# A change to a kernel

A Trainium2 kernel in raw Bass. Each change is traced through the code before it is run; then its result is given, and at the end why.

## The inputs

From the reference program:

~~~python
D_MODEL = 1024
BATCH = 1
SEQ = 256
DEPTH = 1
GDN_HEADS = 8
GDN_DK = 128
GDN_DV = 128
GDN_CONV = 4
GDN_CHUNK = 64
DIL_PATTERN = ((128, 1), (512, 4), (2048, 16))
DIL_HEADS_PER_GROUP = 4
DIL_HD = 128
DIL_BLOCK = 128
N_EXPERTS = 64
TOP_K = 8
N_GROUPS = 8
TOPK_GROUPS = 4
D_EXPERT = 256
D_SHARED = 256
ROUTE_SCALE = 2.5
MOE_TOKEN_BLOCK = 512
EPS = 1e-6
GDN_QK_W = GDN_HEADS * GDN_DK
GDN_V_W = GDN_HEADS * GDN_DV
N_DIL_GROUPS = len(DIL_PATTERN)
DIL_HEADS = N_DIL_GROUPS * DIL_HEADS_PER_GROUP
DIL_W = DIL_HEADS * DIL_HD
DIL_OUT_W = DIL_HEADS_PER_GROUP * DIL_HD
SPLIT_WIDTHS = (GDN_QK_W, GDN_QK_W, GDN_V_W, GDN_V_W, GDN_HEADS, GDN_HEADS,
                DIL_W, DIL_W, DIL_W, D_MODEL, D_MODEL)
IN_W = sum(SPLIT_WIDTHS)
SPLIT_OFFSETS = tuple(sum(SPLIT_WIDTHS[:i + 1]) for i in range(len(SPLIT_WIDTHS) - 1))
DEPTH_2 = 2
N_MIXERS = 2
N_META = 16
N_HEADS = 8
HEAD_DIM = D_MODEL // (2 * N_HEADS)
V_DIM = 2 * HEAD_DIM
CONV_WIDTH = 3
CONV_GROUPS = 8
def setup_inputs(seed=0):
    out = dict(first_inputs(seed))
    for name, value in second_inputs(seed + 1).items():
        if name != "x":
            out[name + "_2"] = value
    return out
def setup_inputs(seed=0):
    import zlib
    import numpy as np
    out = dict(_drawn_inputs(seed))
    spreads = {}
    factors = {'dil_q_norm_g': 3.562, 'dil_k_norm_g': 3.084}
    for name, (base, spread) in spreads.items():
        noise = np.random.default_rng([zlib.crc32(name.encode()), seed]).standard_normal(out[name].shape)
        drawn = base * np.exp(spread * noise) if base else spread * noise
        out[name] = __import__('jax').numpy.asarray(drawn.astype(out[name].dtype))
    for name, factor in factors.items():
        out[name] = (out[name] * factor).astype(out[name].dtype)
    return out
~~~

## The kernel

This version passes the check below. Parts that the changes do not touch are left out, as marked.

~~~python
from contextlib import ExitStack
import concourse.bass as bass
import numpy as np
from concourse import mybir
ALU = mybir.AluOpType
ACT = mybir.ActivationFunctionType
AX = mybir.AxisListType
F32 = mybir.dt.float32
F32R = mybir.dt.float32r
P = 128
D = 1024
KB = 8
T = 256
META = 16
L = T + META
NH = 8
NSLOT = 4
NG = 3
NE = 64
DFF = 4096
EPS = 1e-6
BIG = 1e30
LAM0 = 0.2
RAW = 4
SMALL = [("c", 8), ("b_ada", 48), ("g_mix", 8), ("g_ffn", 8), ("conv", 96), ("gdn_g", 1),
         ("dq_g", 1), ("dk_g", 1), ("norm2", 64), ("conv2", 24), ("subln", 1),
         ("a_log", 8), ("dt", 8), ("rbias", 64)]
LEVELS = [1, 2, 4, 8, 16, 32, 64]
CONST = {"cn": [("ident", 128), ("ones", 128), ("tri", 128), ("eps", 1)],
# ... lines 30 to 32 left out
def columns(table):
    at, out = 0, {}
    for name, n in table:
        out[name] = (at, n)
        at += n
    return out, at
# ... lines 39 to 42 left out
    def low(a, b, s):
        return (a // (2 * s) == b // (2 * s)) & (a // s % 2 == 1) & (b // s % 2 == 0)
    def dil(q, k, g):
        dist = q - k
        ok = (dist >= 0) & ((dist <= 128) if g == 0 else (dist % (4 if g == 1 else 16) == 0))
        return np.where(ok, 0.0, -BIG)
    def away(q0, nk):
        dist = (i + q0) - np.arange(nk)[None, :]
        return np.where(dist >= 0, -dist, -BIG)
# ... lines 52 to 58 left out
class Tok:
    def __init__(self, q, n):
        self.q, self.n, self.used = q, n, False
class Queue:
    def __init__(self, name, sem):
        self.name, self.sem, self.ops = name, sem, []
    def add(self, fn, waits):
        t = Tok(self, len(self.ops))
        for w in waits:
            if w is not None:
                w.used = True
        self.ops.append((fn, [w for w in waits if w is not None], t))
        return t
    def number(self):
        n = 0
        for _, _, t in self.ops:
            if t.used and t.q is self:
                n += 1
            t.value = n
# ... lines 78 to 92 left out
class DmaLine:
    def __init__(self, sem):
        self.sem, self.count = sem, 0
    def start(self, queue, out, in_, waits):
        self.count += 16
        t = Tok(self, self.count)
        t.value = self.count
        queue.add(lambda e: e.dma_start(out, in_).then_inc(self.sem, 16), waits)
        return t
class Buf:
    def __init__(self, ap):
        self.ap, self._free, self.held = ap, [], False
    def __getitem__(self, k):
        return self.ap[k]
    @property
    def free(self):
        return self._free
    @free.setter
    def free(self, toks):
        self._free, self.held = list(toks), False
class Ring:
    def __init__(self, aps):
        self.bufs, self.n = [Buf(a) for a in aps], 0
    def take(self):
        for _ in self.bufs:
            b = self.bufs[self.n % len(self.bufs)]
            self.n += 1
            if not b.held:
                b.held = True
                return b
        raise AssertionError("every buffer is held")
def stream_plan():
# ... lines 125 to 131 left out
    before = None
    for e in [NE] + list(range(NE)):
        out += [("w_eg", e), ("w_eu", e)]
        if before is not None:
            out.append(("w_ed", before))
        before = e
# ... lines 138 to 146 left out
def weave(mains, side, num, den):
    n = 0
    mains = list(mains)
    while mains:
        for g in list(mains):
            if next(g, mains) is mains:
                mains.remove(g)
                continue
            n += num
            while n >= den:
                n -= den
                next(side, None)
def drain(g):
    for _ in g:
        pass
def program(nc, ins, out):
# ... lines 163 to 165 left out
    with ctx:
        def sb(name, cols, dt=F32, scope=ctx):
            return scope.enter_context(nc.sbuf_tensor(name, [P, cols], dt))
        def sbr(name, cols, scope=ctx):
            return sb(name + "_h", cols, F32R, scope)[:, :], sb(name + "_l", cols, F32R, scope)[:, :]
        def sem(name):
            return ctx.enter_context(nc.semaphore(name))
        pe, act, dve, pool, sp = (Queue(n, sem("s_" + n)) for n in ("pe", "act", "dve", "pool", "sp"))
        psum = [ctx.enter_context(nc.psum_tensor(f"ps{i}", [P, 512], F32)) for i in range(8)]
        raw = sb("wraw", RAW * 2048)
        sm_t = sb("sm", nsm)
        cn_t = sb("cn", ncn)
        R = sb("R", KB * L)[:, :].rearrange("p (k t) -> p k t", k=KB)
        HH, HL = (a.rearrange("p (k t) -> p k t", k=KB) for a in sbr("H", KB * L))
        YR = sbr("Y", KB * L)
        wpair = [sbr(f"w{i}", 2048) for i in range(2)]
        def sm(name, a=0, n=None):
            o, w = SM[name]
            return sm_t[:, o + a:o + a + (w - a if n is None else n)]
        def cn(name, a=0, n=None):
            o, w = CN[name]
            return cn_t[:, o + a:o + a + (w - a if n is None else n)]
        ident, ones = cn("ident"), cn("ones")
        def fetch(name, scope, waits):
            table, total = columns(CONST[name])
            t_ = sb("k" + name, total, scope=scope)
            def get(n):
                o, w = table[n]
                return t_[:, o:o + w]
            get.tok = DmaLine(sem("s_" + name)).start(sp, t_[:, :], ins[name], waits)
            return get
        def fetch_all(name, cols, scope, waits):
            t_ = sb("k" + name, cols, scope=scope)[:, :]
            return t_, DmaLine(sem("s_" + name)).start(sp, t_, ins[name], waits)
        misc = [DmaLine(sem(f"s_m{i}")) for i in range(4)]
        t_sm = misc[1].start(act, sm_t[:, :], ins["small"], [])
        t_x = misc[2].start(act, R, ins["x"], [])
        t_cn = misc[0].start(act, cn_t[:, :], ins["cn"], [])
        plan = stream_plan()
        lines = [DmaLine(sem(f"s_w{i}")) for i in range(RAW)]
        raws = [Buf(raw[:, i * 2048:(i + 1) * 2048]) for i in range(RAW)]
        state = {"at": 0, "loaded": 0, "split": 0, "pairs": 0, "eager": False}
        units = {}
        def source(name, n):
            if n == NE and name in ("w_eg", "w_eu", "w_ed"):
                return ins[{"w_eg": "w_sg", "w_eu": "w_su", "w_ed": "w_sd"}[name]]
            return ins[name][n]
        class Unit:
            pass
        def f32(ap):
            return ap.bitcast(F32)
        def weights(*key):
            n = state["at"]
            assert plan[n] == key, (plan[n], key)
            state["at"] += 1
            while state["loaded"] < min(len(plan), n + RAW):
                m = state["loaded"]
                b = raws[m % RAW]
# ... lines 224 to 232 left out
        def split_next():
            while state["split"] < state["loaded"]:
                if plan[state["split"]][0] != "w_ada":
                    u = units[state["split"]]
                    i = state["pairs"] % 2
                    free = pair_free[i]
                    u.i, (u.h, u.l) = i, wpair[i]
                    a, b, c = (x.rearrange("p (k m n) -> p m k n", k=KB, m=2) for x in (u.h, u.l, u.raw.ap))
                    todo = [m for m in range(2) if u.part[m] is None and free[m] is not None]
                    if len(todo) == 2:
                        th = copy(act, u.h, u.raw.ap, [u.tok] + free[0] + free[1])
                        u.part = [tt(dve, u.l, u.raw.ap, f32(u.h), ALU.subtract, [th] + free[0] + free[1])] * 2
                    else:
                        for m in todo:
                            th = copy(act, a[:, m], c[:, m], [u.tok] + free[m])
                            u.part[m] = tt(dve, b[:, m], c[:, m], f32(a[:, m]), ALU.subtract, [th] + free[m])
                    for m in todo:
                        free[m] = None
                    if None in u.part:
                        return
                    u.split = u.part[1]
                    u.raw.free = [u.split]
                    state["pairs"] += 1
                state["split"] += 1
        def half_used(u, t):
            if not state["eager"]:
                return
            u.half = True
            pair_free[u.i][0] = [t]
            split_next()
        def used(m, u, t):
            half_used(u, t) if m == 0 else used_up(u, t)
        def used_up(u, t):
            if hasattr(u, "i"):
                pair_free[u.i][1] = [t]
                if not u.half:
                    pair_free[u.i][0] = [t]
                if state["eager"]:
                    split_next()
            else:
                u.raw.free = [t]
        def block_of(u, k, c0, n=P, parts=KB):
            w = 2048 // parts
            return u.h[:, k * w + c0:k * w + c0 + n], u.l[:, k * w + c0:k * w + c0 + n]
        def mm(out_ap, pairs, waits, start=True, stop=True, skip=False):
            def f(e):
                n = len(pairs)
                for i, (a, b) in enumerate(pairs):
                    r = e.matmul(out_ap, a, b, start=start and i == 0, stop=stop and i == n - 1,
                                 skip_group_check=skip)
                return r
            return pe.add(f, waits)
        def mm3(out_ap, pairs, waits, start=True, stop=True, skip=False):
            ab = []
            for (ah, al), (bh, bl) in pairs:
                ab += [(ah, bh), (ah, bl), (al, bh)]
            return mm(out_ap, ab, waits, start, stop, skip)
        def two(pair, *idx):
            return pair[0][idx], pair[1][idx]
        def tr(out_ap, in_ap, waits, n=P):
            return pe.add(lambda e: e.transpose(out_ap, in_ap, cn_t[0:n, CN["ident"][0]:CN["ident"][0] + n]), waits)
        def actf(o, i, func, waits, **kw):
            return act.add(lambda e: e.activation(o, i, func, **kw), waits)
        def tt(q, o, a, b, op, waits):
            return q.add(lambda e: e.tensor_tensor(o, a, b, op), waits)
        def ts(q, o, a, s1, s2, op0, op1, waits):
            if s2 is None:
                return q.add(lambda e: e.tensor_scalar(o, a, s1, None, op0), waits)
            return q.add(lambda e: e.tensor_scalar(o, a, s1, s2, op0, op1), waits)
        def stt(o, a, s, b, op0, op1, waits):
            return dve.add(lambda e: e.scalar_tensor_tensor(out=o, in0=a, scalar=s, in1=b, op0=op0, op1=op1), waits)
        def copy(q, o, a, waits):
            if q is act:
                return actf(o, a, ACT.Copy, waits)
            return q.add(lambda e: e.tensor_copy(o, a), waits)
        def recip(o, a, waits):
            return dve.add(lambda e: e.reciprocal(o, a), waits)
        def memset(q, o, v, waits):
            return q.add(lambda e: e.memset(o, v), waits)
        def rmax(o, a, ax, waits):
            return dve.add(lambda e: e.tensor_reduce(o, a, ax, ALU.max), waits)
        banks = Ring([p[:, :] for p in psum])
        eps = cn("eps")
        s1r = Ring([sb(f"st{i}", 512)[:, :] for i in range(4)])
        def rstd(src, n, scale, waits):
            b = s1r.take()
            t1 = actf(b[:, 0:n], src, ACT.Sqrt, list(waits) + b.free + [t_cn], bias=eps, scale=scale)
            t2 = recip(b[:, 0:n], b[:, 0:n], [t1])
            return b, t1, t2
        class Rstd:
            def __init__(self, sq, nt, scale, waits):
                self.sv, self.bk, self.nt = str_.take(), banks.take(), nt
                for i in range(nt):
                    self.sq = mm(self.bk[:, i:i + 1], [(sq[:, i * P:(i + 1) * P], ones[:, 0:1])], list(waits) + self.bk.free)
                r_ = self.sv[:, 0:nt]
                self.t1 = actf(r_, self.bk[:, 0:nt], ACT.Sqrt, [self.sq, t_cn] + self.sv.free, bias=eps, scale=scale)
                self.t2 = recip(r_, r_, [self.t1])
            def spread(self):
                for i in range(self.nt):
                    t = mm(self.bk[:, i * P:(i + 1) * P], [(self.sv[:, i:i + 1].to_broadcast([P, P]), ident)], [self.t1, self.t2])
                self.sv.free = [t]
                return self.bk, t
        def split(oh, ol, src, waits, low=pool):
            th = copy(act, oh, src, waits)
            return tt(low, ol, src, f32(oh), ALU.subtract, [th] + list(waits))
        sqr = Ring([sb(f"sq{i}", 512)[:, :] for i in range(3)])
        tfr = Ring([sb(f"tf{i}", 512)[:, :] for i in range(3)])
        class Stats:
            def __init__(self, n, lag=0):
                self.bk, self.n, self.k, self.lag = banks.take(), n, 0, lag
                self.squares = []
            def sum_up(self, lag):
                while len(self.squares) > lag:
                    k, s, t = self.squares.pop(0)
                    self.t = mm(self.bk[:, 0:self.n], [(ones, s[:, 0:self.n])], [t, t_cn] + self.bk.free, start=k == 0, stop=k == KB - 1)
                    s.free = [self.t]
            def add(self, a, tok):
                s, n, k = sqr.take(), self.n, self.k
                w = [tok] + s.free
                if k % 3 == 0:
                    t = actf(s[:, 0:n], a, ACT.Square, w)
                else:
                    t = tt(pool if k % 3 == 2 else dve, s[:, 0:n], a, a, ALU.mult, w)
                self.squares.append((k, s, t))
                self.sum_up(self.lag)
                self.k += 1
            def done(self):
                assert self.k == KB
                self.sum_up(0)
                rs, ta, tb = rstd(self.bk[:, 0:self.n], self.n, 1.0 / D, [self.t])
                self.bk.free = [ta]
                return rs, tb
        def scaled(x, c0, rs, t_src, gcol, put, t_g=None):
            n = L - c0
            rs, tb = rs
            out_t = []
            for k in range(KB):
                f = tfr.take()
                t = stt(f[:, 0:n], x[:, k, c0:L], gcol(k), rs[:, 0:n], ALU.mult, ALU.mult, [tb, t_g, t_src[k]] + f.free)
                r, f.free = put(k, f[:, 0:n], t)
                out_t.append(r)
            rs.free = [t]
            return out_t
        def to_h(c0, rs, t_src, gcol, shift=None, t_g=None):
            def put(k, f, t):
                h, l = HH[:, k, c0:L], HL[:, k, c0:L]
                if shift is not None:
                    t = ts(dve, f, f, shift(k), None, ALU.add, None, [t])
                th = copy(act, h, f, [t])
                tl = tt(pool, l, f, f32(h), ALU.subtract, [th])
                return tl, [tl]
            return scaled(R, c0, rs, t_src, gcol, put, t_g)
        csl = sb("csl", 8)
        mod = sb("mod", 48)
        s1g = sb("s1g", 8)
        gb = sb("gb", 160)
        lm = sb("lm", 8)
        str_ = Ring([sb(f"sms{i}", 8)[:, :] for i in range(6)])
        sd, sg = ExitStack(), ExitStack()
        qkvz = [Buf(sb(f"qkvz{i}", 2048, scope=sd if i < 2 else sg)[:, :].rearrange("p (b t) -> p b t", b=8)) for i in range(4)]
        wb_ = sbr("wb", 128, sg)
        wb, t_wb = fetch_all("w_ba", 128, sg, [])
        t_cs = actf(csl[:, :], sm("c"), ACT.Silu, [t_sm])
        def ada(n, bk, at):
            w = weights("w_ada", n)
            if n < 8:
                ta = ts(dve, w.k[:, 0, :], w.k[:, 0, :], csl[:, 0:1], None, ALU.mult, None, [w.tok, t_cs])
                for k in range(1, 6):
# ... lines 401 to 403 left out
                for m in range(2):
                    t = mm(bk[:, at + m:at + m + 1], [(w.k[:, k, m * P:(m + 1) * P], ones[:, 0:1]) for k in (6, 7, 5)],
                           [ta, tb, t_cn] + bk.free)
            else:
                for m in range(2):
                    t = mm(bk[:, at + m:at + m + 1], [(w.k[:, k, m * P:(m + 1) * P], csl[:, k:k + 1]) for k in range(KB)],
                           [w.tok, t_cs] + bk.free)
            used_up(w, t)
            if n < 8:
                return t
            t2 = tt(dve, mod[:, 2 * n:2 * n + 2], bk[:, at:at + 2], sm("b_ada", 2 * n, 2), ALU.add, [t, t_sm])
            return t2
        st = Stats(T)
        for k in range(KB):
            st.add(R[:, k, META:L], t_x)
        rs0 = st.done()
        bk = banks.take()
        for n in range(8):
            t_mod1 = ada(n, bk, 2 * n)
        t_mod1 = tt(dve, mod[:, 0:16], bk[:, 0:16], sm("b_ada", 0, 16), ALU.add, [t_mod1, t_sm])
        bk.free = [t_mod1]
# ... lines 425 to 427 left out
        HX = (HH[:, :, META:L], HL[:, :, META:L])
        def proj(w, m, o, waits, x=HX, tx=None, k0=0, k1=KB):
            for k in range(k0, k1):
                t = mm3(o, [(block_of(w, k, m * P), two(x, slice(None), k, slice(None)))],
                        [w.part[m], tx[k] if tx else None] + (list(waits) if k == 0 else []), start=k == 0, stop=k == KB - 1)
            return t
        def unit2(key, waits, x=HX, tx=None):
            w = weights(*key)
            bk = banks.take()
            for m in range(2):
                for k in (0, 4):
                    t = proj(w, m, bk[:, m * T:(m + 1) * T], bk.free if m == 0 else [], x=x, tx=tx, k0=k, k1=k + 4)
                    if (m, k) == (0, 4):
                        half_used(w, t)
                    if (m, k) != (1, 4):
                        yield None
            used_up(w, t)
            yield bk, t
        GA, GB = qkvz[0].ap, qkvz[1].ap
        cg = fetch("cg", sg, [])
        conv = sm("conv").rearrange("p (b j) -> p b j", b=24)
        def project_pair(p, S):
            B = qkvz[p]
            S["B"] = B.ap
            for j in range(4):
                for r in unit2(("w_in", 4 * j + p), [], tx=t_h):
                    if r is None:
                        yield
                bk, t = r
# ... lines 457 to 460 left out
                if j == 3:
                    t2 = actf(ys, bk.ap.rearrange("p (m t) -> p m t", m=2), ACT.Silu, [t] + B.free)
                    bk.free = [t2]
                    S["z"] = t2
                else:
                    for m in range(2):
                        b = 8 * j + 2 * p + m
# ... lines 468 to 484 left out
            for j in range(2):
                ys = B[:, 2 * j:2 * j + 2, :]
                b, t = rs[j].spread()
                t = stt(ys, ys, float(P) ** -0.5 if j == 0 else 1.0, b.ap.rearrange("p (m t) -> p m t", m=2), ALU.mult, ALU.mult, [t])
                b.free = [t]
                S["qk"[j]] = t
# ... lines 491 to 498 left out
        YH = tuple(a[:, 0:2048].rearrange("p (h t) -> p h t", h=8) for a in YR)
        t_y = [None] * 8
        def bc4(x):
            return x.unsqueeze(1).to_broadcast([P, 4, P])
        def b4(bank):
            return bank.ap.rearrange("p (m j) -> p m j", m=4)
        def delta(p, S0):
            B = S0["B"]
            def cols(b, i):
                return B[:, b, i * P:(i + 1) * P]
# ... lines 509 to 523 left out
            UO, PB, QK = A, X, D2
            for n, (m, i) in enumerate(mats):
                h = 2 * p + m
                t = ts(dve, X[:, n, :], gbk[:, n * P:(n + 1) * P], gc[:, i, h:h + 1], None, ALU.subtract, None,
                       [t_gb, t_gc] + X.free)
            t1 = tt(pool, A[:, :, :], X[:, :, :], bc4(cg("pm1")), ALU.add, [t, cg.tok] + A.free)
            t2 = tt(dve, D2[:, :, :], X[:, :, :], bc4(cg("pm2")), ALU.subtract, [t, cg.tok] + D2.free)
            t1 = actf(A[:, :, :], A[:, :, :], ACT.Exp, [t1], scale=-1.0)
            t2 = actf(D2[:, :, :], D2[:, :, :], ACT.Exp, [t2])
            t_x = actf(X[:, :, :], b4(gbk), ACT.Exp, [t1, t2, t])
            gbk.free = [t, t_x]
            t3 = tt(dve, A[:, :, :], b4(kk), A[:, :, :], ALU.mult, [t1, t_kk])
            kk.free = [t3]
            for n, (m, i) in enumerate(mats):
                h = 2 * p + m
                t3b = ts(dve, A[:, n, :], A[:, n, :], beta[:, i, h:h + 1], None, ALU.mult, None, [t3, t_beta])
            yield
            qk = banks.take()
            for n, (m, i) in enumerate(mats):
                t_qk = mm(qk[:, n * P:(n + 1) * P], [(k_(m, i), q_(m, i))], [tq, tk] + qk.free)
            t_qkd = tt(dve, QK[:, :, :], b4(qk), D2[:, :, :], ALU.mult, [t_qk, t2])
            qk.free = [t_qkd]
            yield
            atb = banks.take()
            for n in range(4):
                t4 = tr(atb[:, n * P:(n + 1) * P], A[:, n, :], [t3b] + atb.free)
            t5 = copy(act, AT[:, :, :], b4(atb), [t4] + AT.free)
            atb.free = [t5]
            t6 = tt(pool, M[:, :, :], A[:, :, :], bc4(cg("lo1")), ALU.mult, [t3b] + M.free)
            t_m = tt(pool, M[:, :, :], bc4(ident), M[:, :, :], ALU.subtract, [t6])
            t7 = tt(dve, N[:, :, :], AT[:, :, :], bc4(cg("up1")), ALU.mult, [t5] + N.free)
            t_n = tt(dve, N[:, :, :], bc4(ident), N[:, :, :], ALU.subtract, [t7])
            t_uo = tt(pool, UO[:, :, :], AT[:, :, :], bc4(cg("up2")), ALU.mult, [t5, t4, t6])
            yield
            tt_ = {}
            for m in range(2):
# ... lines 560 to 568 left out
                tb.free = [e2]
                e3 = tt(pool, w_["qd"].ap, q_(m, 1), X[:, 2 * m + 1, :], ALU.mult, [t_x, tq] + w_["qd"].free)
                tt_[m] = [e0, e1, e2, e3]
            t_pb = [tt_[1][3]]
# ... lines 573 to 597 left out
            A.free = AT.free = M.free = X.free = [t_n, t_m, t_uo]
            def small(dst, lhs, rhs, waits, lfree, q=act):
                bu = banks.take()
                a = mm(bu[:, 0:P], [(lhs, rhs)], list(waits) + bu.free)
                c = copy(q, dst.ap, bu[:, 0:P], [a] + dst.free)
                bu.free = [c]
                for f in lfree:
                    f.free = [a]
                return a, c
# ... lines 607 to 660 left out
        def gate(first, G, tg, war):
            for u in range(4):
                for r in unit2(("w_in", first + u), [], tx=t_h):
                    if r is None:
                        yield
                bk, t = r
                c = actf(G[:, 2 * u:2 * u + 2, :], bk.ap.rearrange("p (m t) -> p m t", m=2), ACT.Sigmoid, [t] + war)
                bk.free = [c]
                tg[u] = c
                yield
# ... lines 671 to 719 left out
        def more_pairs():
            yield from project_pair(2, Ss[2])
            yield from project_pair(3, Ss[3])
        def both_gates():
            yield from gate(34, GA, t_ga, qkvz[0].free)
            yield from gate(38, GB, t_gb_, qkvz[1].free)
# ... lines 726 to 752 left out
                def norm(rs=rs, ys=ys, u=u, c=c):
                    bs, f2 = rs.spread()
                    t = stt(ys, ys, sm("dq_g" if u < 6 else "dk_g"), bs.ap.rearrange("p (m t) -> p m t", m=2), ALU.mult, ALU.mult, [f2, c])
                    bs.free = [t]
                    t_qd[2 * u] = t_qd[2 * u + 1] = t
# ... lines 758 to 762 left out
        YB = tuple(a.rearrange("p (h t) -> p h t", h=4) for a in sbr("YB", 1024, se))
        sf = ExitStack()
        QD = sb("QD", 6144, scope=sf)[:, :].rearrange("p (b t) -> p b t", b=24)
        VD = sb("VD", 3072, scope=sf)[:, :].rearrange("p (t n) -> p t n", t=2)
# ... lines 767 to 787 left out
        def dil_attention(s):
            if True:
                yb = banks.take()
                for i in range(2):
# ... lines 792 to 794 left out
                    for g in range(NG):
                        h = g * NSLOT + s
                        o_ = (b2 if i and g == 2 else b1)
                        c0 = 0 if (i and g == 2) else g * nk
                        t = mm(o_[:, c0:c0 + nk], [(QD[:, h, i * P:(i + 1) * P], QD[:, 12 + h, 0:nk])],
                               [t_qd[h], t_qd[12 + h]] + o_.free)
                    pb = pr.take()
                    sc = float(P) ** -0.5
                    dmk = cd("dm1") if i else cd("dm0")
                    if i:
                        ta = stt(pb[:, 0:512], b1[:, 0:512], sc, dmk[:, 0:512], ALU.mult, ALU.add, [t, cd.tok] + pb.free)
                        tb = stt(pb[:, 512:768], b2[:, 0:256], sc, dmk[:, 512:768], ALU.mult, ALU.add, [t])
                        b1.free, b2.free = [ta], [tb]
                        n = 768
                    else:
                        tb = stt(pb[:, 0:384], b1[:, 0:384], sc, dmk, ALU.mult, ALU.add, [t, cd.tok] + pb.free)
                        b1.free = [tb]
# ... lines 812 to 822 left out
                    for j0 in range(0, nb, 4):
                        bt = banks.take()
                        j1 = min(nb, j0 + 4)
                        for j in range(j0, j1):
                            tx = tr(bt[:, (j - j0) * P:(j - j0 + 1) * P], pb[:, j * P:(j + 1) * P], [t] + bt.free)
                        c1 = copy(act, pt[:, j0 * P:j1 * P], bt[:, 0:(j1 - j0) * P], [tx] + pt.free)
                        bt.free = [c1]
                    pb.free = [tx]
# ... lines 831 to 838 left out
                    pt.free = [t]
                c = copy(act, YB[0][:, s, :], yb[:, 0:T], [t] + over)
                c = tt(dve, YB[1][:, s, :], yb[:, 0:T], f32(YB[0][:, s, :]), ALU.subtract, [c])
                yb.free = [c]
# ... lines 843 to 845 left out
        def up_gdn():
            for u in range(4):
                for r in unit2(("w_up_gdn", u), [], x=YH, tx=t_y):
                    if r is None:
                        yield
                bk, t = r
# ... lines 852 to 858 left out
        def project_set(o):
            yield from project_dil([o, o + 2, o + 4, o + 6, o + 8, o + 10])
            yield from project_v([o, o + 2, o + 4])
# ... lines 862 to 870 left out
        for u in range(2):
            w = weights("w_up_dil", u)
            for v in range(2):
                bk = banks.take()
                for m in range(2):
                    t = mm3(bk[:, m * T:(m + 1) * T],
                            [(block_of(w, k, (2 * v + m) * P, parts=4), two(YB, slice(None), k, slice(None))) for k in range(4)],
                            [w.split] + t_yb + bk.free)
                j = 4 * u + 2 * v
                b, a = GB[:, j:j + 2, :], GA[:, j:j + 2, :]
                c = tt(dve, b, b, bk.ap.rearrange("p (m t) -> p m t", m=2), ALU.mult, [t, t_gb_[j // 2]])
                bk.free = [c]
                c = tt(pool, b, b, a, ALU.add, [c, t_ga[j // 2]])
                t_mg[j] = t_mg[j + 1] = split(YH[0][:, j:j + 2, :], YH[1][:, j:j + 2, :], b, [c] + over2)
            used_up(w, t)
        t_r = [None] * KB
        st = Stats(T)
        for u in range(4):
            for r in unit2(("w_out", u), [], x=YH, tx=t_mg):
# ... lines 890 to 896 left out
            for m in range(2):
                st.add(R[:, 2 * u + m, META:L], t_r[2 * u + m])
        se.close()
        sd.close()
        t = ts(dve, s1g[:, :], mod[:, 32:40], 1.0, None, ALU.add, None, [t_mod2])
        t_s2 = tt(dve, s1g[:, :], s1g[:, :], sm("g_ffn"), ALU.mult, [t])
        t_h2 = to_h(META, st.done(), t_r, lambda k: s1g[:, k:k + 1], shift=lambda k: mod[:, 24 + k:25 + k], t_g=t_s2)
        sx = ExitStack()
        rt = sb("rt", 704, scope=sx)
# ... lines 906 to 914 left out
        CT = sb("CT", T, scope=sx)[:, :]
        wr_ = sbr("wr", 512, sx)
        wr, t_wr = fetch_all("w_r", 512, sx, [t_r[7]])
        t_wr = split(wr_[0], wr_[1], wr, [t_wr, t_r[7]])
        acc = banks.bufs[0:4]
        mb = Ring([])
        mb.bufs = banks.bufs[4:8]
        for b in acc:
            assert not b.held
        t_ct = None
        def route():
            nonlocal t_ct
            bk = mb.take()
            t = mm3(bk[0:64, 0:T], [((wr_[0][:, 64 * k:64 * k + 64], wr_[1][:, 64 * k:64 * k + 64]), two(HX, slice(None), k, slice(None)))
                                    for k in range(KB)], t_h2 + [t_wr] + bk.free)
            t = copy(act, CT[0:64, :], bk[0:64, 0:T], [t, t_r[7]])
            bk.free = [t]
            yield
            bk = mb.take()
            for i in range(2):
                t = tr(bk[:, i * 64:(i + 1) * 64], CT[0:64, i * P:(i + 1) * P], [t] + bk.free, n=64)
# ... lines 936 to 950 left out
            t1 = tt(dve, mk4, sel.rearrange("p t (g e) -> p t g e", g=8), gmb, ALU.mult, [t])
            t2 = ts(dve, gm, gm, -1.0, BIG, ALU.add, ALU.mult, [t1])
            t = tt(dve, mk4, mk4, gmb, ALU.add, [t2])
            for i in range(2):
                tl = dve.add(lambda e, i=i: e.max(m8[:, i, :], mk[:, i, :]), [t])
# ... lines 956 to 963 left out
            yield
            bk = mb.take()
            for i in range(2):
                t = tr(bk[0:64, i * P:(i + 1) * P], cmb[:, i, :], [t_c] + bk.free)
            t_ct = copy(dve, CT[0:64, :], bk[0:64, 0:T], [t])
            bk.free = [t_ct]
            yield
        afr = Ring([sb(f"af{i}", 512, scope=sx)[:, :] for i in range(2)])
        arr = [sbr(f"ar{i}", 512, sx) for i in range(2)]
        arr_free = [[], []]
        cbs = Ring([sb(f"cb{i}", 256, scope=sx)[:, :] for i in range(2)])
        def down(e, i, ta):
            w = weights("w_ed", e)
            ah, al = arr[i]
            tj = [None] * KB
            for j in range(KB):
                bi = j // 2
                t = mm3(acc[bi][:, (j % 2) * T:(j % 2 + 1) * T],
                        [(block_of(w, f, j * P, parts=2), (ah[:, f * T:(f + 1) * T], al[:, f * T:(f + 1) * T])) for f in range(2)],
                        [ta, w.split] + acc[bi].free, start=(e == NE and j % 2 == 0), stop=(e == NE - 1), skip=True)
                tj[j] = t
            used_up(w, t)
            arr_free[i] = [t]
            return tj
        state["eager"] = True
        prev = None
        router = route()
        next(router)
        for e in [NE] + list(range(NE)):
            bg, bu = mb.take(), mb.take()
            w = weights("w_eg", e)
            for f in range(2):
                tg = proj(w, f, bg[:, f * T:(f + 1) * T], bg.free, tx=t_h2)
            used_up(w, tg)
            if e in (NE, 0):
                next(router)
            w = weights("w_eu", e)
            if e < NE:
                bc, cb = mb.take(), cbs.take()
                tcb = mm(bc[:, 0:T], [(cn_t[0:64, CN["ident"][0] + e:CN["ident"][0] + e + 1].to_broadcast([64, P]), CT[0:64, :])],
                         [t_ct] + bc.free)
                tcc = copy(act, cb[:, 0:T], bc[:, 0:T], [tcb] + cb.free)
                bc.free = [tcc]
            for f in range(2):
                tu = proj(w, f, bu[:, f * T:(f + 1) * T], bu.free, tx=t_h2)
            used_up(w, tu)
            a = afr.take()
            t1 = actf(a.ap, bg[:, :], ACT.Silu, [tg] + a.free)
            bg.free = [t1]
            if prev is not None:
                down(*prev)
            a3 = a.ap.rearrange("p (f t) -> p f t", f=2)
            if e < NE:
                t1 = tt(pool, a3, a3, cb[:, 0:T].unsqueeze(1).to_broadcast([P, 2, T]), ALU.mult, [t1, tcc])
                cb.free = [t1]
            t2 = tt(dve, a.ap, a.ap, bu[:, :], ALU.mult, [t1, tu])
            bu.free = [t2]
            i = e % 2 if e < NE else 1
            t3 = split(arr[i][0], arr[i][1], a.ap, [t2] + arr_free[i])
            a.free = [t3]
            prev = (e, i, t3)
        t_acc = down(*prev)
        t_acc = [t_acc[j | 1] for j in range(KB)]
        for j in range(KB):
            t_r[j] = stt(R[:, j, META:L], acc[j // 2][:, (j % 2) * T:(j % 2 + 1) * T], mod[:, 40 + j:41 + j], R[:, j, META:L],
                         ALU.mult, ALU.add, [t_acc[j]])
            acc[j // 2].free = [t_r[j]]
        st = Stats(L)
        for j in range(KB):
            st.add(R[:, j, :], t_r[j])
        t_acc = t_acc[KB - 1]
        sx.close()
        n2 = sm("norm2").rearrange("p (i k) -> p i k", i=8)
        s2 = ExitStack()
        MT = sb("MT", KB * L, scope=s2)[:, :].rearrange("p (b t) -> p b t", b=KB)
        HF = (HH, HL)
        OT = tuple(a.rearrange("p (b t) -> p b t", b=KB) for a in YR)
        QT = [(0, 16), (16, 128), (144, 128)]
        def one(bk):
            return bk[:, 0:L]
        def add_mix(rs, t_src, gi, c0, st=None):
            def put(k, f, t):
                t = tt(pool, R[:, k, c0:L], R[:, k, c0:L], f, ALU.add, [t])
                if st is not None:
                    st.add(R[:, k, c0:L], t)
                return t, [t]
            return scaled(MT, c0, rs, t_src, lambda k: n2[:, gi, k:k + 1], put)
        def mixer_out(layer, tx):
            toks = []
            sm_ = Stats(L, 1)
            for u in range(4):
                w = weights("w_out2", 4 * layer + u)
                for m in range(2):
                    bk = banks.take()
                    t = proj(w, m, one(bk), bk.free, x=OT, tx=tx)
                    used(m, w, t)
                    c = copy(act if m else dve, MT[:, 2 * u + m, :], one(bk), [t])
                    bk.free = [c]
                    toks.append(c)
                    sm_.add(MT[:, 2 * u + m, :], c)
            st_ = Stats(L)
            return add_mix(sm_.done(), toks, 4 * layer + 1, 0, st_), st_
        def mlp(layer, tr_, rs, c0):
            th = to_h(0, rs, tr_, lambda k: n2[:, 4 * layer + 2, k:k + 1])
            n = L - c0
            sc_ = ExitStack()
            X2 = tuple(a.rearrange("p (b t) -> p b t", b=32) for a in sbr(f"X{layer}", 32 * L, sc_))
            toks = []
            for u in range(16):
                w = weights("w_up2", 16 * layer + u)
                for m in range(2):
                    bk = banks.take()
                    t = proj(w, m, bk[:, 0:n], bk.free, x=(HH[:, :, c0:L], HL[:, :, c0:L]), tx=th)
                    used(m, w, t)
                    b = 2 * u + m
                    f = tfr.take()
                    c = actf(f[:, 0:n], bk[:, 0:n], ACT.Relu, [t] + f.free)
                    c2 = tt(dve, f[:, 0:n], f[:, 0:n], bk[:, 0:n], ALU.mult, [c])
                    bk.free = [c2]
                    c3 = split(X2[0][:, b, c0:L], X2[1][:, b, c0:L], f[:, 0:n], [c2])
                    f.free = [c3]
                    toks.append(c3)
            dt_ = []
            sm_ = Stats(n, 2)
            for g in range(4):
                bks = [banks.take(), banks.take()]
                for kc in range(4):
                    w = weights("w_down2", 16 * layer + 4 * g + kc)
                    for m in range(2):
                        for k in range(KB):
                            t = mm3(bks[m][:, 0:n], [(block_of(w, k, m * P), two(X2, slice(None), 8 * kc + k, slice(c0, L)))],
                                    [w.split, toks[8 * kc + k]] + bks[m].free, start=kc == 0 and k == 0, stop=kc == 3 and k == KB - 1)
                    used_up(w, t)
                for m in range(2):
                    c = copy(act if m else dve, MT[:, 2 * g + m, c0:L], bks[m][:, 0:n], [t])
                    bks[m].free = [c]
                    dt_.append(c)
                    sm_.add(MT[:, 2 * g + m, c0:L], c)
            sc_.close()
            st_ = None if layer else Stats(L)
            return add_mix(sm_.done(), dt_, 4 * layer + 3, c0, st_), st_
        t_hh = to_h(0, st.done(), t_r, lambda k: n2[:, 0, k:k + 1])
        sa = ExitStack()
        lam_, t_l = fetch_all("lam", 256, sa, [t_acc])
        s = sqr.take()
        sv_ = s[:, 0:128].rearrange("p (a d) -> p a d", a=2)
        lv2 = lam_.rearrange("p (a b d) -> p a b d", a=2, b=2)
        t = tt(dve, sv_, lv2[:, :, 0, :], lv2[:, :, 1, :], ALU.mult, [t_l] + s.free)
        t = dve.add(lambda e: e.tensor_reduce(lm[:, 0:2], sv_, AX.X, ALU.add), [t])
        s.free = [t]
        t = actf(lm[:, 0:2], lm[:, 0:2], ACT.Exp, [t])
        t = tt(dve, lm[:, 2:3], lm[:, 0:1], lm[:, 1:2], ALU.subtract, [t])
        t_lam = ts(dve, lm[:, 2:3], lm[:, 2:3], LAM0, None, ALU.add, None, [t])
        t_sub = ts(dve, lm[:, 3:4], sm("subln"), 1.0 - LAM0, None, ALU.mult, None, [t_sm])
        QK2 = sb("QK2", 16 * L, scope=sa)[:, :].rearrange("p (b t) -> p b t", b=16)
        VV = sb("VV", 3072, scope=sa)[:, :].rearrange("p (t n) -> p t n", t=3)
        ps_ = Ring([sb(f"pp{i}", 544, scope=sa)[:, :].rearrange("p (c k) -> p c k", c=2) for i in range(3)])
        at_ = Ring([sb(f"at{i}", 384, scope=sa)[:, :].rearrange("p (j q) -> p j q", j=3) for i in range(2)])
        t_over = t_acc
        t_vz = memset(pool, VV[:, 0, :], 0.0, [t_over, t_r[7]])
        for b in at_.bufs:
            b.free = [memset(pool, b[:, 0, :], 0.0, [t_over, t_r[7]])]
        for b in ps_.bufs:
            b.free = [t_over, t_r[7], t3]
        c2 = fetch("c2", sa, [t_over, t_r[7], t3])
        tqk = [None] * 16
        t_vv = [None] * 4
        t_ot = [None] * NH
        def project_heads(p):
            for j in range(2):
                w = weights("w_in2", 4 * j + p)
                for m in range(2):
                    bk = banks.take()
                    for k in (0, 4):
                        t = proj(w, m, one(bk), bk.free, x=HF, tx=t_hh, k0=k, k1=k + 4)
                        if k == 0:
                            yield
                    used(m, w, t)
                    b = 8 * j + 2 * p + m
                    c = actf(QK2[:, b, :], one(bk), ACT.Copy, [t, t_over, t3], scale=1.0 if j else 0.125)
                    bk.free = [c]
                    tqk[b] = c
                    yield
            w = weights("w_in2", 8 + p)
            for i, (q0, nq) in enumerate(QT):
                bk = banks.take()
                for k in range(KB):
                    t = mm3(bk[:, 0:256], [(two(HF, slice(None), k, slice(q0, q0 + P)), block_of(w, k, 0, 256))],
                            [w.split, t_hh[k]] + bk.free, start=k == 0, stop=k == KB - 1)
                if i == 2:
                    used_up(w, t)
                c = copy(dve, VV[0:nq, i, p * 256:(p + 1) * 256], bk[0:nq, 0:256], [t, t_vz])
                bk.free = [c]
                yield
            t_vv[p] = c
        def attend(h):
            p = h // 2
            if True:
                slope = 2.0 ** (-(h + 1))
                ob = banks.take()
                for i, (q0, nq) in enumerate(QT):
# ... lines 1165 to 1189 left out
                    at = at_.take()
                    c1 = copy(act, at[0:16, 0, 0:nq], bt[0:16, 0:nq], [tx] + at.free)
                    if i:
                        c1 = copy(act, at[:, 1:i + 1, 0:nq], bt[:, P:(i + 1) * P].rearrange("p (j q) -> p j q", j=i), [tx])
                    bt.free = [c1]
                    pb.free = [tx]
# ... lines 1196 to 1199 left out
                f = tfr.take()
                c = copy(act, f[:, 0:L], one(ob), [t] + f.free)
                ob.free = [c]
                s = sqr.take()
                d = tt(pool, s[:, 0:L], f[:, 0:L], f[:, 0:L], ALU.mult, [c] + s.free)
                yield
                bs = banks.take()
# ... lines 1207 to 1211 left out
                rs.free = [t]
                t_ot[h] = split(OT[0][:, h, :], OT[1][:, h, :], f[:, 0:L], [t])
                f.free = [t_ot[h]]
                yield
        state["eager"] = False
        drain(project_heads(0))
        for p in range(4):
            side = project_heads(p + 1) if p < 3 else iter(())
            weave([attend(2 * p), attend(2 * p + 1)], side, 2, 3)
            drain(side)
        state["eager"] = True
        tr_, st = mixer_out(0, t_ot)
        sa.close()
        tr_, st = mlp(0, tr_, st.done(), 0)
        t_hh = to_h(0, st.done(), tr_, lambda k: n2[:, 4, k:k + 1])
        sa = ExitStack()
        BCU = sb("BCU", 24 * L, scope=sa)[:, :].rearrange("p (b t) -> p b t", b=24)
# ... lines 1229 to 1231 left out
        for p in range(4):
            tb_ = {}
            for j in range(3):
                w = weights("w_in2", 12 + 4 * j + p)
                for m in range(2):
                    bk = banks.take()
                    t = proj(w, m, one(bk), bk.free, x=HF, tx=t_hh)
                    used(m, w, t)
                    c = copy(act, BCU[:, 8 * j + 2 * p + m, :], one(bk), [t, tr_[7]])
                    bk.free = [c]
                    tb_[j, m] = c
            for m in range(2):
                k = 2 * p + m
                u_ = BCU[:, 16 + k, :]
                y_ = yv.take()
                t = tt(pool, u_, u_, BCU[:, 8 + k, :], ALU.mult, [tb_[1, m], tb_[2, m]])
                t = ts(dve, y_.ap, u_, cv[:, k, 2:3], None, ALU.mult, None, [t] + y_.free)
                for j in (1, 2):
                    t = stt(y_[:, j:L], u_[:, 0:L - j], cv[:, k, 2 - j:3 - j], y_[:, j:L], ALU.mult, ALU.add, [t])
                t = tt(pool, y_.ap, y_.ap, BCU[:, k, :], ALU.mult, [t, tb_[0, m]])
                t_ot[k] = split(OT[0][:, k, :], OT[1][:, k, :], y_.ap, [t])
                y_.free = [t_ot[k]]
        tr_, st = mixer_out(1, t_ot)
        sa.close()
        tr_, _ = mlp(1, tr_, st.done(), META)
        t_out = misc[3].start(sp, out, R[:, :, META:L], tr_)
        s2.close()
        for q in (pe, act, dve, pool, sp):
            q.number()
        block = ctx.enter_context(nc.Block())
        @block.tensor
        def _(e):
            pe.emit(e)
        @block.scalar
        def _(e):
            act.emit(e)
        @block.vector
        def _(e):
            dve.emit(e)
        @block.gpsimd
        def _(e):
            pool.emit(e)
        @block.sync
        def _(e):
            sp.emit(e)
            e.wait_ge(t_out.q.sem, t_out.value)
def tile_weights(w, cols=256):
    K, N = w.shape
    return np.ascontiguousarray(w.reshape(K // P, P, N // cols, cols).transpose(2, 1, 0, 3)).reshape(N // cols, P, -1)
def by_feature(v):
    v = np.asarray(v)
    return v.reshape(-1, P).T
def kernel(**inputs):
# ... lines 1285 to 1331 left out
    ins = {k[3:]: nc.dram_tensor(k, v.shape, F32, kind="ExternalInput").ap() for k, v in arrays.items()}
    out = nc.dram_tensor("out_0", (P, KB, T), F32, kind="ExternalOutput").ap()
# ... lines 1334 to 1338 left out
~~~

## The check

Each version is built for the chip and then run in the instruction-level simulator with its race detector on. The run must end, and the outputs must be finite and agree with the reference within bounds. A version can fail by a data race, a semaphore race, a deadlock, NaN or inf, wrong values, a read of memory that it has not written, or a refusal by the build. The simulator fills memory that was never written with NaN and refuses most reads of bytes that still belong to an earlier tile. The race detector takes semaphore waits and drains, with what follows from them, as order. Queue order serves between TensorE's matmuls and transposes, except in the row-tile case below; on another engine it does not order a compute instruction's write after an earlier compute instruction's read, whatever the distance. It also counts as data races, when nothing orders them, two engines on one PSUM bank and 32-partition quadrant, reads included; two matmuls from different row tiles of one tiling mode into one bank and quadrant; and two Pool instructions in which different Q7 cores both read or both write the same 16 partitions, the cores being counted from each operand's start partition. A wait on an engine's compute instruction covers its earlier compute instructions. Most reads of SBUF or PSUM bytes last written under another tensor's name are refused, padding included.

## Change 1, to the kernel above

~~~diff
--- before.py
+++ after.py
@@ -338,8 +338,8 @@
         sqr = Ring([sb(f"sq{i}", 512)[:, :] for i in range(3)])
         tfr = Ring([sb(f"tf{i}", 512)[:, :] for i in range(3)])
         class Stats:
-            def __init__(self, n, lag=0):
-                self.bk, self.n, self.k, self.lag = banks.take(), n, 0, lag
+            def __init__(self, n, lag=0, by=(act, dve, pool), bank=None):
+                self.bk, self.n, self.k, self.lag, self.by = bank or banks.take(), n, 0, lag, by
                 self.squares = []
             def sum_up(self, lag):
                 while len(self.squares) > lag:
@@ -349,10 +349,11 @@
             def add(self, a, tok):
                 s, n, k = sqr.take(), self.n, self.k
                 w = [tok] + s.free
-                if k % 3 == 0:
+                q = self.by[k % len(self.by)]
+                if q is act:
                     t = actf(s[:, 0:n], a, ACT.Square, w)
                 else:
-                    t = tt(pool if k % 3 == 2 else dve, s[:, 0:n], a, a, ALU.mult, w)
+                    t = tt(q, s[:, 0:n], a, a, ALU.mult, w)
                 self.squares.append((k, s, t))
                 self.sum_up(self.lag)
                 self.k += 1
@@ -1006,11 +1007,12 @@
                 bc.free = [tcc]
             for f in range(2):
                 tu = proj(w, f, bu[:, f * T:(f + 1) * T], bu.free, tx=t_h2)
-            used_up(w, tu)
+            if e != NE - 1:
+                used_up(w, tu)
             a = afr.take()
             t1 = actf(a.ap, bg[:, :], ACT.Silu, [tg] + a.free)
             bg.free = [t1]
-            if prev is not None:
+            if prev is not None and e != NE - 1:
                 down(*prev)
             a3 = a.ap.rearrange("p (f t) -> p f t", f=2)
             if e < NE:
@@ -1019,17 +1021,19 @@
             t2 = tt(dve, a.ap, a.ap, bu[:, :], ALU.mult, [t1, tu])
             bu.free = [t2]
             i = e % 2 if e < NE else 1
-            t3 = split(arr[i][0], arr[i][1], a.ap, [t2] + arr_free[i])
+            t3 = split(arr[i][0], arr[i][1], a.ap, [t2] + arr_free[i], dve if e == NE - 1 else pool)
             a.free = [t3]
+            if e == NE - 1:
+                used_up(w, tu)
+                down(*prev)
             prev = (e, i, t3)
         t_acc = down(*prev)
         t_acc = [t_acc[j | 1] for j in range(KB)]
+        st = Stats(L, by=(act,), bank=mb.take())
         for j in range(KB):
             t_r[j] = stt(R[:, j, META:L], acc[j // 2][:, (j % 2) * T:(j % 2 + 1) * T], mod[:, 40 + j:41 + j], R[:, j, META:L],
                          ALU.mult, ALU.add, [t_acc[j]])
             acc[j // 2].free = [t_r[j]]
-        st = Stats(L)
-        for j in range(KB):
             st.add(R[:, j, :], t_r[j])
         t_acc = t_acc[KB - 1]
         sx.close()
@@ -1043,7 +1047,7 @@
             return bk[:, 0:L]
         def add_mix(rs, t_src, gi, c0, st=None):
             def put(k, f, t):
-                t = tt(pool, R[:, k, c0:L], R[:, k, c0:L], f, ALU.add, [t])
+                t = tt(dve, R[:, k, c0:L], R[:, k, c0:L], f, ALU.add, [t])
                 if st is not None:
                     st.add(R[:, k, c0:L], t)
                 return t, [t]
@@ -1061,7 +1065,7 @@
                     bk.free = [c]
                     toks.append(c)
                     sm_.add(MT[:, 2 * u + m, :], c)
-            st_ = Stats(L)
+            st_ = Stats(L, by=(act,))
             return add_mix(sm_.done(), toks, 4 * layer + 1, 0, st_), st_
         def mlp(layer, tr_, rs, c0):
             th = to_h(0, rs, tr_, lambda k: n2[:, 4 * layer + 2, k:k + 1])
@@ -1100,7 +1104,7 @@
                     dt_.append(c)
                     sm_.add(MT[:, 2 * g + m, c0:L], c)
             sc_.close()
-            st_ = None if layer else Stats(L)
+            st_ = None if layer else Stats(L, by=(act,))
             return add_mix(sm_.done(), dt_, 4 * layer + 3, c0, st_), st_
         t_hh = to_h(0, st.done(), t_r, lambda k: n2[:, 0, k:k + 1])
         sa = ExitStack()
~~~

### Trace

1. The hunks, in order.
 - `Stats.__init__` gains `by` and `bank`, and the bank becomes `bank or banks.take()`.
 - `Stats.add` picks its engine as `self.by[k % len(self.by)]`.
 - At e = 63, `used_up(w, tu)` and `down(*prev)` move below the activation split, whose low half goes to `dve` instead of `pool`.
 - After the experts, `Stats(L, by=(act,), bank=mb.take())` is made before the residual loop, and `st.add` joins that loop.
 - `add_mix` adds into `R` on `dve` instead of `pool`.
 - Two `st_` statistics square on `act` only. No new tensor or semaphore appears.

2. The default `by=(act, dve, pool)`. For k = 0, 1, 2 it gives act, dve, pool, and k = 7 gives dve. The old code gave act for k % 3 == 0, pool for k % 3 == 2 and dve otherwise, so unnamed callers are unchanged. The three queues exist before the class statement evaluates the default. Could `bank or ...` discard a given bank? `Buf` defines `__getitem__` but neither `__len__` nor `__bool__`, so an instance is true and is kept.

3. Weight order at e = 63. The plan ends w_eg 63, w_eu 63, w_ed 62, w_ed 63. The calls are `weights("w_eg", 63)`, `weights("w_eu", 63)`, then `down(62, ...)` inside the moved block, then `down(63, ...)` after the loop. The assertion `plan[n] == key` sees the same sequence. At the moved `used_up(w, tu)`, `w` still names the w_eu unit, since `down` has its own local `w`.

4. Does the deferral leave a pair unsplit or close a cycle? With two pairs, say eg63 uses slot i and eu63 slot 1-i. `used_up(w, tg)` runs before the hunk and frees slot i, which lets w_ed 62 be split there. The deferred `used_up` frees 1-i for w_ed 63, and it still precedes the `weights` call in `down(62)`. Parts of `weights` are left out, but its call order and the units released before each call are the same as before.
 Queue order is now: act has Silu, then the split's `copy`, then the weight copy for ed63; dve has `t2`, the split's subtract, then the weight subtract; pool has the multiply by `cb`. The split waits on `tg`, `tu`, `tcc` and `arr_free[1]`, all from PE work already issued ahead of `down(62)`. The cycle would need one of them to come from `down(62)`, and none does.

5. Activation buffers. e = 62 has i = 0 and e = 63 has i = 1. `arr_free[1]` was set by `down(61, 1, ...)`, called during e = 62. So the split at e = 63 overwrites `arr[1]` only after PE finished with expert 61, while the late `down(62)` reads `arr[0]`. `prev` is still (62, 0, t3 of 62) when that call is made, because the reassignment follows it. The dve subtract writes an F32R tile from SBUF inputs starting at partition 0, which is legal, and it waits on `th` and `t2`.

6. `t3` is now a dve token and is reused later: `b.free = [t_over, t_r[7], t3]`, the `c2` fetch, and the QK2 copies. Does something overlaying the released `sx` storage lose its order behind pool? Pool's last `sx` access is the `t1` multiply at e = 63, reading `cb` and `a`. Then `t2` on dve waits for `t1`, and the subtract waits for `t2`. A wait on `t3` therefore carries pool's earlier work.
 The `lam` load waits only for `t_acc`. Its PE instruction follows matmuls with `[ta, w.split]`, where `ta` is `t3`, so pool's read, act's copy and dve's reads all precede it. PE's own reads of `arr` and `CT` are covered because PE completes in program order, as the Trainium skill states for matmuls. The pool memsets of `VV` and `at_` wait on `t_over` and `t_r[7]`, which carry the same chain.

7. The bank from `mb.take()`. `mb.bufs` is banks 4 to 7. By the end of e = 63, `bg.free = [t1]` (act), `bu.free = [t2]` and `bc.free = [tcc]` have cleared every `held`, so the take succeeds. The matmul waits `[t, t_cn] + self.bk.free`, which includes that bank's last reader. Its `start` clears written-bits in its own 2 KiB bank; the accumulators are banks 0 to 3, so the partial sums are untouched. `done()` assigns `self.bk.free = [ta]`, which clears `held` before `project_heads` takes banks. Later bank rotation shifts by one, but each take still waits on its buffer's `free`.

8. The joined loop. j = 0: dve writes `R[:, 0, META:L]` from acc[0] columns 0 to 255; act squares `R[:, 0, :]`, 272 columns, waiting on `t_r[0]`; PE accumulates with start. j = 4 reads acc[2], and j = 7 reads acc[3] and stops the group. Dve reads banks 0 to 3 while PE writes one of 4 to 7, so bank and quadrant never coincide. The dve write for j + 1 and the act read of j are disjoint rows of `R`. Columns 0 to 15 came with the `x` load, which dve has long since passed on its way to `t_r[j]`. The three `sqr` buffers recycle: with lag 0, each `s.free` is set inside `add`.

9. `add_mix` on dve. The new write of `R` follows dve reads of `R` by the earlier `to_h`, and queue order does not order a write after a read there. It waits on `[t]`, the `scaled` stt on the same queue; `number` counts any used token of its own queue, as `t7` to `t_n` already uses one. A wait on that later dve instruction covers the earlier dve reads. Readers on act (the squares) were waited for by PE, then Sqrt, then the reciprocal behind `tb` of the `to_h` in between. The input `f` is also produced by that same waited stt.

10. Who depended on the pool token from `add_mix`? `f.free = [t]` now holds a dve token, a valid wait for any next user. `t_src[k]` goes to dve stt instructions. The BCU copy waits `[t, tr_[7]]`; its `t` rests on `t_hh`, the pool tokens returned by `to_h`, so pool stays covered. For `X2` over the closed `sa`, the projections also wait on `th` pool tokens. The output DMA waits on all eight `tr_`, now dve. Lines around `yv` are left out; the printed uses wait on pool and act tokens that follow `tr_[7]`.

11. `MT` rewritten in `mlp` with `[t]` only. That PE token follows `to_h`, which follows `tb`, which needs all eight act squares; square 7 waits for the dve add 7, itself after every stt read of `MT`. The first set of squares, pool's included, was waited for by PE. So moving the add and squares shortens the chain without cutting it.

12. Weighing: no step leaves an open fault, and the values are the same sums on other engines. The riskiest access is the reuse of `sx` storage now that `t3` is no longer pool's; it is closed by `t2 = tt(dve, a.ap, a.ap, bu[:, :], ALU.mult, [t1, tu])`, which ties pool's last read under the dve token. The forecast is that the version passes.

Verdict before the run: it passes the check (chance of passing: 93 in 100).

### Result

The version passed the check.

## Why change 1 passed

A near version failed with a data race:

~~~text
PsumBankConflict: PSUM bank conflict (core 0): PE WRITE(ps3) and the earlier DVE READ(ps3) both use PSUM bank 3, partitions 0-31, and nothing orders them: the earlier instruction is DVE instruction #841 and engine PE is only synchronized with DVE instructions through #835.
[cut]
~~~

From that version to this one:

~~~diff
--- before.py
+++ after.py
@@ -339,6 +339,6 @@
         tfr = Ring([sb(f"tf{i}", 512)[:, :] for i in range(3)])
         class Stats:
-            def __init__(self, n, lag=0, by=(act, dve, pool)):
-                self.bk, self.n, self.k, self.lag, self.by = banks.take(), n, 0, lag, by
+            def __init__(self, n, lag=0, by=(act, dve, pool), bank=None):
+                self.bk, self.n, self.k, self.lag, self.by = bank or banks.take(), n, 0, lag, by
                 self.squares = []
             def sum_up(self, lag):
@@ -1030,5 +1030,5 @@
         t_acc = down(*prev)
         t_acc = [t_acc[j | 1] for j in range(KB)]
-        st = Stats(L, by=(act,))
+        st = Stats(L, by=(act,), bank=mb.take())
         for j in range(KB):
             t_r[j] = stt(R[:, j, META:L], acc[j // 2][:, (j % 2) * T:(j % 2 + 1) * T], mod[:, 40 + j:41 + j], R[:, j, META:L],
~~~

The place most easily broken is the statistics bank, now taken before the residual loop. `acc = banks.bufs[0:4]` are ordinary members of `banks`, none marked held, and their `free` lists get the residual reads only inside the loop, at `acc[j // 2].free = [t_r[j]]`.

The near version took the bank by `banks.take()`. The ring handed out ps3, which is `acc[3]`. The first `ones` matmul then waited on ps3's old `free` and on square 0, hence `t_r[0]`, while `t_r[6]` and `t_r[7]` still had to read ps3. The message says just that: PE WRITE(ps3), DVE READ(ps3) #841, PE synchronized only through #835. Six instructions apart fits j = 6 against j = 0 (likely; the message names no j).

`bank=mb.take()` keeps it right. `mb.bufs = banks.bufs[4:8]` excludes every accumulator, and the chosen bank's `free` already holds its last reader. The old code was safe because `Stats(L)` came after the loop, with `free` up to date. The rule, two engines on one PSUM bank and quadrant need order, is in the message and in the Trainium skill's PSUM page.

On a chip. No chip run of this version is shown, and a pass in the simulator leaves that open.

The trace in hindsight. The forecast was right. Step 7 decided it: "`mb.bufs` is banks 4 to 7", with the accumulators in banks 0 to 3, and step 8 adds that dve reads and PE writes never share a bank. The near run shows the alternative colliding on bank 3.

Step 3 is false in "The plan ends w_eg 63, w_eu 63, w_ed 62, w_ed 63": only the expert part ends so, since `weights("w_in2", ...)`, `w_out2`, `w_up2` and `w_down2` follow under the same assertion. Its last `w_ed` entry lies in left-out lines. Step 4 leaned on partly left-out `weights`, and step 10 on left-out lines around `yv`; the pass settles both for the simulator. Step 12 ranked the `sx` reuse above the bank choice, though the near failure came from the bank.

To carry over. When a change takes a PSUM bank earlier than before, check which banks the ring can return and whether that bank's `free` list already names its last reader at the moment the waits are built. Accumulators that share the ring without being held are the case to look for.
